# A change to a kernel

A Trainium2 kernel in Tile for eight cores. Each change is traced through the code before it is run; then its result is given, and at the end why.

## The inputs

From the reference program:

~~~python
D_MODEL = 2048
BATCH = 1
SEQ = 256
DEPTH = 2
HEAD_DIM = 128
N_A = DEPTH // 2
N_B = DEPTH - N_A
N_HEADS_A = 12
N_KV_A = 2
HPG_A = N_HEADS_A // N_KV_A
CMP_LEN = 32
CMP_STRIDE = 16
CMP_HIDDEN = 256
SLC_BLK = 64
N_SEL = 16
WIN_A = 512
Q_BLK_A = 64
DIL_CONFIGS = ((128, 1), (512, 4), (2048, 16))
N_DIL_GROUPS = len(DIL_CONFIGS)
DIL_HEADS = 4
N_KV_B = DIL_HEADS
Q_BLK_B = 128
N_MEM = 256
N_MEM_HEADS = 4
D_FF = -(-(8 * D_MODEL) // (3 * 256)) * 256
ROPE_THETA = 10000.0
EPS = 1e-6
NEG_INF = -1e30
TINY = 1e-30
A_Q = N_HEADS_A * HEAD_DIM
A_KV = 6 * N_KV_A * HEAD_DIM
A_GATE = 3 * N_HEADS_A
MEM_Q = N_MEM_HEADS * HEAD_DIM
A_IN = A_Q + A_KV + A_GATE + MEM_Q
A_OUT_IN = A_Q + MEM_Q
B_Q = N_DIL_GROUPS * DIL_HEADS * HEAD_DIM
B_IN = B_Q + MEM_Q
B_OUT_IN = DIL_HEADS * HEAD_DIM + MEM_Q
kernel_name = "yoco_nsa_dilated_mem_swiglu"
~~~

The reference program's inputs, by name, type and shape, before any split over the cores:

~~~text
x: bfloat16 [1, 256, 2048]
mem: bfloat16 [1, 256, 2048]
a_norm_attn: bfloat16 [1, 2048]
a_w_in: bfloat16 [1, 2048, 3620]
a_gate_bias: bfloat16 [1, 36]
a_cmp_pe_k: bfloat16 [1, 32, 128]
a_cmp_w1_k: bfloat16 [1, 4096, 256]
a_cmp_w2_k: bfloat16 [1, 256, 128]
a_cmp_pe_v: bfloat16 [1, 32, 128]
a_cmp_w1_v: bfloat16 [1, 4096, 256]
a_cmp_w2_v: bfloat16 [1, 256, 128]
a_norm_mem: bfloat16 [1, 2048]
a_w_mem_kv: bfloat16 [1, 2048, 1024]
a_w_out: bfloat16 [1, 2048, 2048]
a_norm_ffn: bfloat16 [1, 2048]
a_w_gate: bfloat16 [1, 2048, 5632]
a_w_up: bfloat16 [1, 2048, 5632]
a_w_down: bfloat16 [1, 5632, 2048]
kv_norm: bfloat16 [2048]
w_kv_shared: bfloat16 [2048, 1024]
b_norm_attn: bfloat16 [1, 2048]
b_w_in: bfloat16 [1, 2048, 2048]
b_norm_mem: bfloat16 [1, 2048]
b_w_mem_kv: bfloat16 [1, 2048, 1024]
b_w_out: bfloat16 [1, 1024, 2048]
b_norm_ffn: bfloat16 [1, 2048]
b_w_gate: bfloat16 [1, 2048, 5632]
b_w_up: bfloat16 [1, 2048, 5632]
b_w_down: bfloat16 [1, 5632, 2048]
final_norm: bfloat16 [2048]
~~~

## The kernel

This version passes the check below. Parts that the changes do not touch are left out, as marked.

~~~python
import numpy as np
import ml_dtypes
import concourse.bass as bass
from concourse import mybir
S8 = ("core_a", "core_b", "hbm")
BF = mybir.dt.bfloat16
H = mybir.dt.float16
HS = 1.0 / 16
F32 = mybir.dt.float32
ACT = mybir.ActivationFunctionType
OP = mybir.AluOpType
X = mybir.AxisListType.X
G8 = [list(range(8))]
D = 2048
KT = 16
T = 128
FF = 704
EPS = 1e-6
SCALE = 128 ** -0.5
TINY = 1e-30
NEG = -1e30
def input_shard_spec():
# ... lines 23 to 45 left out
def _consts():
# ... lines 47 to 51 left out
    for c in range(8):
        for h in range(2):
# ... lines 54 to 58 left out
            masks[c, 0:96, (MA0, MA1)[h]:(MA0, MA1)[h] + n] = np.tile(causal, (6, 1))
# ... lines 60 to 62 left out
            masks[c, 0:96, (MC0, MC1)[h]:(MC0, MC1)[h] + nb] = np.tile(cm, (6, 1))
# ... lines 64 to 82 left out
def kernel(tc, ins, outs):
    nc = tc.nc
    out = outs[0]
    V, A, P, PE = nc.vector, nc.scalar, nc.gpsimd, nc.tensor
# ... lines 87 to 94 left out
    with tc.sbuf_pool(name="sb", bufs=1) as sb, tc.sbuf_pool(name="wk", bufs=2) as wk, \
            tc.psum_pool(name="ps", bufs=1) as ps, tc.manual_schedule():
        SY = mybir.DependencyInfo(mybir.DependencyClass.Sync, mybir.DependencyReason.DATA)
        chain = []
        def ld(o, i):
            return nc.sync.dma_start(out=o, in_=i)
        def lds(o, i):
            return nc.scalar.dma_start(out=o, in_=i)
        depths = [3]
        def ldw(o, i):
            depth = depths[0]
            d = nc.sync.dma_start(out=o, in_=i)
            if len(chain) >= depth:
                tc.add_manual_dep(d.ins, chain[-depth].ins.name, SY, reason="paced load")
            chain.append(d)
            return d
        def bank(name, dt=F32):
            return ps.tile([128, 512 if dt == F32 else 1024], dt, name=name, tag="b", bufs=8)
        early2 = sb.tile([128, 2 * KT * FF], BF, name="early2", tag="wgu")
        xin = [early2[:, D * h:D * h + D] for h in range(2)]
        ident = sb.tile([128, 128], BF, name="ident")
        gsrc0 = sb.tile([16, 128], BF, name="gsrc0")
        gsrc = sb.tile([86, 128], BF, name="gsrc")
        cs = sb.tile([128, 2, 256], F32, name="cs")
        fl = sb.tile([128, 6], F32, name="fl")
        gnames = ("a_norm_attn", "a_norm_mem", "kv_norm", "b_norm_attn", "b_norm_mem", "a_norm_ffn", "b_norm_ffn", "final_norm")
        def ld_gain(i):
            n = gnames[i]
            v = ins[n] if n in ("kv_norm", "final_norm") else ins[n][0]
            o = 16 * i if i < 5 else 80 + 2 * (i - 5)
            ld(gsrc[o:o + (16 if i < 5 else 2), :], v.rearrange("(k p) -> k p", p=128))
        ld(xin[0], ins["x"][0, 0:128, :])
        lds(ident[:], id_d[:, :])
# ... lines 128 to 130 left out
        wkt = sb.tile([128, KT, 128], BF, name="wkt")
        ok_ = sp * 128 + ((sp + 2) // 8) * 256 + 1536
        ld(wkt[:], win[:, :, bass.ds(ok_, 128)])
        wv = sb.tile([128, KT, 64], BF, name="wv")
        ov = sp * 64 + (sp // 4) * 256 + 2304
        ld(wv[:], win[:, :, bass.ds(ov, 64)])
        pes = sb.tile([8, 128], BF, name="pes")
# ... lines 138 to 141 left out
        wq = sb.tile([128, KT, 256], BF, name="wq")
# ... lines 143 to 146 left out
        early = sb.tile([128, 6 * D], H, name="early", tag="wdown")
# ... lines 148 to 152 left out
        xo = wk.tile([128, 2, 256], BF, name="xo", tag="qc")
        w1 = sb.tile([128, 2, 4, 256], BF, name="w1")
        w2 = sb.tile([128, 2, 2, 128], BF, name="w2")
        for i, n in enumerate("kv"):
            ldw(w1[:, i], ins[f"a_cmp_w1_{n}"][0].rearrange("(l p) c -> p l c", p=128))
        wg = sb.tile([128, KT, 36], BF, name="wg")
# ... lines 159 to 161 left out
        wmem = [sb.tile([128, KT, 128], BF, name="wmema", tag="wmem"), sb.tile([128, KT, 128], BF, name="wmemb", tag="wkt")]
        def load_wmem(l):
            src = ins["ab"[l] + "_w_mem_kv"][0].rearrange("(k p) c -> p k c", p=128)
            for k in range(0, KT, 4):
                ldw(wmem[l][:, k:k + 4], src[:, k:k + 4])
                if l == 0 and k == 4:
                    ld_gain(6)
                    ld_gain(7)
        def load_wout(l):
            kt = 16 if l == "a" else 8
            t = sb.tile([128, kt, 256], BF, name=f"wout{l}", tag="wq")
            src = ins[f"{l}_w_out"][0].rearrange("(k p) c -> p k c", p=128)
            for k in range(0, kt, 4):
                ldw(t[:, k:k + 4], src[:, k:k + 4])
            return t
        GU = {}
        gu_off = {"X": 0, "G0": 384, "U0": 640, "G1": 896, "U1": 1152}
        def new_gu():
            t = sb.tile([128, 2 * KT * FF], BF, name="wgu", tag="wgu")
            for n, o in gu_off.items():
                c = 384 if n == "X" else 256
                GU[n] = t[:, KT * o:KT * (o + c)].rearrange("p (k c) -> p k c", k=KT)
        def gu_tile(mt, k):
            n, i = {0: ("G0", 0), 1: ("G0", 1), 2: ("G1", 0), 3: ("G1", 1), 4: ("X", 0), 5: ("X", 1), 6: ("X", 2),
                    7: ("U0", 0), 8: ("U0", 1), 9: ("U1", 0), 10: ("U1", 1)}[mt]
            return GU[n][:, k, 128 * i:128 * i + 128]
        def load_gu(l, *names):
            gs = ins[f"{l}_w_gate"][0].rearrange("(k p) c -> p k c", p=128)
            us = ins[f"{l}_w_up"][0].rearrange("(k p) c -> p k c", p=128)
            for n in names:
                parts = {"X": ((0, gs, 512, 192), (192, us, 0, 192)), "G0": ((0, gs, 0, 256),), "G1": ((0, gs, 256, 256),),
                         "U0": ((0, us, 192, 256),), "U1": ((0, us, 448, 256),)}[n]
                for k in range(0, KT, 4):
                    for o, src, c, w in parts:
                        ldw(GU[n][:, k:k + 4, o:o + w], src[:, k:k + 4, c:c + w])
        def load_dn(l):
            wdt = sb.tile([128, 6, D], BF, name=f"wdown{l}", tag="wdown")
            ds_ = ins[f"{l}_w_down"][0]
            for k in range(5):
                for j in range(2):
                    ldw(wdt[:, k, 1024 * j:1024 * j + 1024], ds_[128 * k:128 * k + 128, 1024 * j:1024 * j + 1024])
            ldw(wdt[0:64, 5, :], ds_[640:704, :])
            return wdt
        load_wmem(0)
        gb = sb.tile([1, 36], BF, name="gb")
        ld(gb[:], ins["a_gate_bias"][:, :])
        hm = sb.tile([96, 6], F32, name="hm")
        ld(hm[:], hm_d[:, :])
        masks = sb.tile([128, MEND], BF, name="masks")
# ... lines 211 to 219 left out
        identh = sb.tile([128, 128], H, name="identh")
        V.tensor_copy(identh[:], ident[:])
        ones_r = sb.tile([1, 128], BF, name="ones_r")
        V.memset(ones_r[:], 1.0)
        ones_c = sb.tile([128, 1], BF, name="ones_c")
        V.memset(ones_c[:], 1.0)
        mhalf = sb.tile([128, 1], F32, name="mhalf")
        V.memset(mhalf[:], -0.5)
        onesf = sb.tile([128, 128], F32, name="onesf")
        V.memset(onesf[:], 1.0)
        exp6 = sb.tile([32, 2, 96], F32, name="exp6")
# ... lines 231 to 233 left out
        def warm(n):
            p = bank("warm")
            for _ in range(n):
                PE.matmul(p[:, 0:512], lhsT=ident[:], rhs=ident[:].unsqueeze(1).to_broadcast([128, 4, 128]), start=True, stop=True)
        qpadb = [sb.tile([128, 16, 32], H, name=f"qpadb{h}") for h in range(2)]
# ... lines 239 to 241 left out
        g_at = sb.tile([128, 16], F32, name="g_at")
        def g_at_rows():
            tp = bank("tpg", BF)
            PE.transpose(tp[:, 0:16], gsrc0[:], ident[0:16, 0:16])
            V.tensor_copy(g_at[:], tp[:, 0:16])
        gains = sb.tile([128, 86], F32, name="gains")
        def gain_rows():
            tp = bank("tpg", BF)
            PE.transpose(tp[:, 0:86], gsrc[:], ident[0:86, 0:86])
            V.tensor_copy(gains[:], tp[:, 0:86])
        _, g_mem, g_kv, g_b, g_memb = (gains[:, 16 * i:16 * i + 16] for i in range(5))
        g_ffa, g_ffb, g_fin = (gains[:, 80 + 2 * i:82 + 2 * i] for i in range(3))
        def rope_base(i, h):
            t = wk.tile([128, 2, 128], F32, name="rt", tag="rt", bufs=4)
            tok = slice(128 * h, 128 * h + 128)
            P.tensor_scalar(out=t[:, 0], in0=cs[:, 0, tok], scalar1=fl[:, 2 * i:2 * i + 1], scalar2=fl[:, 2 * i + 1:2 * i + 2],
                            op0=OP.mult, op1=OP.add)
            P.tensor_scalar(out=t[:, 1], in0=cs[:, 1, tok], scalar1=fl[:, 2 * i:2 * i + 1], scalar2=None, op0=OP.mult)
            return t
        def rope_scale(t, rb):
            V.tensor_tensor(out=t[:], in0=t[:], in1=rb.unsqueeze(1).to_broadcast([128, 2, 128]), op=OP.mult)
        def bcast_col(col, dst):
            dgf = wk.tile([128, 128], F32, name="dgf", tag="rb", bufs=1)
            V.tensor_scalar(out=dgf[:], in0=ident[:], scalar1=col, scalar2=None, op0=OP.mult)
            p = bank("rbp")
            PE.matmul(p[:, 0:128], lhsT=onesf[:], rhs=dgf[:], start=True, stop=True)
            V.tensor_copy(dst, p[:, 0:128])
        xT = sb.tile([128, KT, 256], H, name="xT", tag="xT")
        xlo = early[:, 0:4096].rearrange("p (k t) -> p k t", k=KT)
        sqj = early[:, 4096:6144]
        mT0 = sb.tile([128, KT, 128], H, name="mT0", tag="h2_all1")
        mT1 = [sb.tile([128, 8, 128], H, name=f"mT1{j}", tag=f"dn{j}_all1") for j in range(2)]
        def mT(h, j):
            return mT0[:, 8 * j:8 * j + 8] if h == 0 else mT1[j][:]
        ctile = early[:, 6144:8192].bitcast(F32).rearrange("p (a t) -> p a t", a=4)
        hT = [sb.tile([128, 2, T], F32, name=f"hT{h}") for h in range(2)]
        rxb, rxc, xb, rta = {}, {}, {}, {}
        def prep_x(h):
            tok = slice(128 * h, 128 * h + 128)
            ss = wk.tile([128, 4], F32, name="ssx")
            if h == 0:
                V.scalar_tensor_tensor(out=sqj.rearrange("p (k t) -> p k t", k=KT), in0=xin[h].rearrange("p (k t) -> p k t", k=KT), scalar=1.0,
                                       in1=xin[h].rearrange("p (k t) -> p k t", k=KT), op0=OP.mult, op1=OP.mult, accum_out=ss[:, 0:1])
            banks = []
            for j in range(2):
                tpx = bank("tpx", BF).rearrange("p (k t) -> p k t", k=8)
                for k in range(8):
                    PE.transpose(tpx[:, k], xin[h][:, 128 * (8 * j + k):128 * (8 * j + k) + 128], ident[:])
                banks.append(tpx)
            if h == 0:
                g_at_rows()
            for k in range(KT):
                A.activation(out=xT[:, k, tok], in_=banks[k // 8][:, k % 8], func=ACT.Copy, scale=g_at[:, k:k + 1])
            xb[h] = (banks, ss)
        def prep_sq(h):
            A.activation(out=sqj.rearrange("p (k t) -> p k t", k=KT), in_=xin[h].rearrange("p (k t) -> p k t", k=KT), func=ACT.Square, accum_out=xb[h][1][:, 0:1])
        def prep_lo(h, k0, k1):
            tok = slice(128 * h, 128 * h + 128)
            for k in range(k0, k1):
                V.scalar_tensor_tensor(out=xlo[:, k, tok], in0=xb[h][0][k // 8][:, k % 8], scalar=g_at[:, k:k + 1], in1=xT[:, k, tok], op0=OP.mult, op1=OP.subtract)
        def prep_r1(h):
            ss = xb[h][1]
            rc_ = sb.tile([128, 1], F32, name=f"rxc{h}")
            V.tensor_scalar(out=ss[:, 1:2], in0=ss[:, 0:1], scalar1=1.0 / D, scalar2=EPS, op0=OP.mult, op1=OP.add)
            P.tensor_tensor(out=rc_[:], in0=ss[:, 1:2], in1=mhalf[:], op=OP.pow)
            rxc[h] = rc_
        def prep_r2(h):
            rb_ = wk.tile([128, 128], F32, name=f"rxb{h}", tag=f"r{h}", bufs=1)
            bcast_col(rxc[h][:], rb_[:])
            rxb[h] = rb_
            for t in rta[h]:
                rope_scale(t, rxb[h][:])
        def blend(pst, n, dst):
            tb = wk.tile([128, 256], H, name="blt", tag="blt", bufs=1)
            A.activation(out=tb[:, 0:n * 128], in_=pst, func=ACT.Copy)
            tq = bank("tpb", H)
            for i in range(n):
                PE.transpose(tq[:, 128 * i:128 * i + 128], tb[:, 128 * i:128 * i + 128], identh[:])
            V.tensor_scalar(out=dst, in0=tq[:, 0:n * 128], scalar1=fl[:, 5:6], scalar2=None, op0=OP.mult)
            V.scalar_tensor_tensor(out=dst, in0=tb[:, 0:n * 128], scalar=fl[:, 4:5], in1=dst, op0=OP.mult, op1=OP.add)
        def fold(t, g, dve=KT):
            for k in range(KT):
                if k < dve:
                    A.activation(out=t[:, k].bitcast(H), in_=t[:, k], func=ACT.Copy, scale=g[:, k:k + 1])
                else:
                    V.tensor_scalar(out=t[:, k].bitcast(H), in0=t[:, k], scalar1=g[:, k:k + 1], scalar2=None, op0=OP.mult)
                yield
        mshs = {}
        def mem_norm_a(h):
            tok = slice(128 * h, 128 * h + 128)
            src = memin[h]
            ss = wk.tile([128, 2], F32, name="ss")
            A.activation(out=sqj.rearrange("p (k t) -> p k t", k=KT), in_=src.rearrange("p (k t) -> p k t", k=KT), func=ACT.Square, accum_out=ss[:, 0:1])
            mshs[h] = ss
        def mem_norm_r(h):
            ss = mshs[h]
            V.tensor_scalar(out=ss[:, 1:2], in0=ss[:, 0:1], scalar1=1.0 / D, scalar2=EPS, op0=OP.mult, op1=OP.add)
            P.tensor_tensor(out=ss[:, 1:2], in0=ss[:, 1:2], in1=mhalf[:], op=OP.pow)
        def mem_norm_b(h):
            sh = memin[h].bitcast(H)
            V.tensor_scalar(out=sh, in0=memin[h], scalar1=mshs[h][:, 1:2], scalar2=None, op0=OP.mult)
        def mem_norm_c(h):
            tok = slice(128 * h, 128 * h + 128)
            sh = memin[h].bitcast(H)
            for j in range(2):
                tpx = bank("tph", H).rearrange("p (k t) -> p k t", k=8)
                for k in range(8):
                    PE.transpose(tpx[:, k], sh[:, 128 * (8 * j + k):128 * (8 * j + k) + 128], identh[:])
                A.activation(out=mT(h, j), in_=tpx, func=ACT.Copy)
        def mem_mm(l):
            p = bank("mkv")
            for k in range(KT):
                for h in range(2):
                    PE.matmul(p[:, 128 * h:128 * h + 128], lhsT=wmem[l][:, k].bitcast(H), rhs=mT(h, k // 8)[:, k % 8], start=(k == 0 and h == 0), stop=(k == KT - 1 and h == 1))
            return p
        def mem_kv(l, dst):
            blend(mem_mm(l)[:, 0:256], 2, dst)
        def rope(pst, n, tab):
            a = wk.tile([128, 2, 128], F32, name="ra", tag="ra")
            b = wk.tile([128, 2, 128], F32, name="rb", tag="rb", bufs=1)
            p3 = pst.rearrange("p (i t) -> p i t", i=n)
            co, si = (tab[:, j].unsqueeze(1).to_broadcast([128, n, 128]) for j in range(2))
            V.tensor_tensor(out=b[0:64, 0:n], in0=p3[64:128], in1=si[64:128], op=OP.mult)
            V.tensor_tensor(out=b[64:128, 0:n], in0=p3[0:64], in1=si[0:64], op=OP.mult)
            V.tensor_tensor(out=a[:, 0:n], in0=p3, in1=co, op=OP.mult)
            return a, b
        def bcast(cc, sem, o, i, **kw):
            inc = cc.remote_dma_broadcast_einops(o, i, remote_sem=sem, **kw)
            cc.wait_inc(sem, inc, acquire=[o])
        class Stat:
            def __init__(self, ssall, name):
                self.ss, self.name = ssall, name
            def a(self):
                p = bank("str")
                PE.matmul(p[:, 0:1], lhsT=self.ss, rhs=ones8[:, 0:1], start=True, stop=True)
                rc = wk.tile([128, 2], F32, name="rcs", tag="rc")
                V.tensor_scalar(out=rc[:, 0:1], in0=p[:, 0:1], scalar1=HS * HS / D, scalar2=HS * HS * EPS, op0=OP.mult, op1=OP.add)
                P.tensor_tensor(out=rc[:, 1:2], in0=rc[:, 0:1], in1=mhalf[:], op=OP.pow)
                self.dgf = wk.tile([128, 512], H, name="dgf", tag="xq", bufs=1)[:].bitcast(F32)[:, 0:128]
                V.tensor_scalar(out=self.dgf, in0=ident[:], scalar1=rc[:, 1:2], scalar2=None, op0=OP.mult)
            def b(self):
                self.r = wk.tile([128, 128], F32, name=self.name, tag="r" + self.name[-1], bufs=1)
                p = bank("rbp")
                PE.matmul(p[:, 0:128], lhsT=onesf[:], rhs=self.dgf, start=True, stop=True)
                V.tensor_copy(self.r[:], p[:, 0:128])
        def xtile(l, n, h, shape, dt=H):
            return sb.tile(shape, dt, name=f"{n}_all{l}{h}", tag=f"{n}_all{h}")
        def send_h(cc, sems, h, gain, dst, ssdst):
            hsrc = hT[h]
            hb = wk.tile([128, 2, T], H, name="hb", tag="hb", bufs=1)
            sqt = wk.tile([128, 2, T], BF, name="sqt", tag="sqt", bufs=1)
            if gain is None:
                V.tensor_scalar(out=hb[:], in0=hsrc[:], scalar1=HS, scalar2=None, op0=OP.mult)
            else:
                for f in range(2):
                    V.tensor_scalar(out=hb[:, f], in0=hsrc[:, f], scalar1=gain[:, f:f + 1], scalar2=HS, op0=OP.mult, op1=OP.mult)
            A.activation(out=sqt[:], in_=hsrc[:], func=ACT.Square)
            bcast(cc, sems[0], dst, hb[:], repeat="R p f t -> S p R f t")
            def sums():
                p = bank("sts")
                for f in range(2):
                    PE.matmul(p[0:1, 0:T], lhsT=ones_c[:], rhs=sqt[:, f], start=(f == 0), stop=(f == 1))
                s1 = wk.tile([1, T], F32, name="s1", tag="s1", bufs=1)
                A.activation(out=s1[:], in_=p[0:1, 0:T], func=ACT.Copy)
                bcast(cc, sems[1], ssdst, s1[:], repeat="R p f -> S (R p) f")
            return sums
        def out_proj(h, o, w, nh):
            p = bank("op")
            for f in range(2):
                for k in range(nh):
                    PE.matmul(p[:, 128 * f:128 * f + 128], lhsT=w[:, k, 128 * f:128 * f + 128], rhs=o[:, :, k, :], start=(k == 0), stop=(k == nh - 1))
            V.tensor_tensor(out=hT[h][:], in0=hT[h][:], in1=p[:, 0:256].rearrange("p (f t) -> p f t", f=2), op=OP.add)
        acts = {}
        def gu_gen(h, rhs, stat):
            act = wk.tile([128, 6, T], H, name="act", tag="act")
            acts[h] = act
            bk = {}
            slots = {5: "U0", 6: "U1", 7: "U2", 8: "U3", 0: "G0", 1: "G1", 2: "G2", 3: "G3", 9: "W0", 4: "W2", 10: "Z0"}
            def mm(mt):
                n, i = slots[mt]
                if n not in bk:
                    bk[n] = bank("gu" + n).rearrange("p (i t) -> p i t", i=4)
                o = bk[n][:, int(i)]
                for k in range(KT):
                    PE.matmul(o, lhsT=gu_tile(mt, k), rhs=rhs[:, k // 2, k % 2], start=(k == 0), stop=(k == KT - 1))
            lo, hi, al = slice(0, 64), slice(64, 128), slice(0, 128)
            def mulr(o, i, sl, n, dst, f32):
                rb = stat.r[sl].unsqueeze(1).to_broadcast([sl.stop - sl.start, n, 128])
                if f32:
                    V.tensor_tensor(out=o[dst], in0=i, in1=rb, op=OP.mult)
                else:
                    V.scalar_tensor_tensor(out=o[dst], in0=i, scalar=0.5 * HS, in1=rb, op0=OP.mult, op1=OP.mult)
            def gate(parts):
                gr = wk.tile([128, 2, T], F32, name="gr", tag="gr", bufs=2)
                for o, i, sl, n in parts:
                    mulr(gr[:, o:o + n], i, sl, n, sl, True)
                if len(parts) == 2:
                    V.tensor_scalar(out=gr[hi, 1], in0=stat.r[hi], scalar1=0.0, scalar2=None, op0=OP.mult)
                th = wk.tile([128, 2, T], F32, name="th", tag="th", bufs=1)
                A.activation(out=th[:], in_=gr[:], func=ACT.Tanh, scale=0.5)
                return gr, th
            def silu(out, g):
                V.scalar_tensor_tensor(out=out, in0=g[1][:], scalar=1.0, in1=g[0][:], op0=OP.add, op1=OP.mult)
            def new_ur():
                return wk.tile([128, 2, T], H, name="ur", tag="ur", bufs=1)
            mm(5)
            yield
            stat.a()
            mm(6)
            yield
            mm(4)
            yield
            stat.b()
            mm(0)
            yield
            mm(1)
            G, U, W = bk["G"], bk["U"], bk["W"]
            g0 = gate([(0, G[:, 0:2], al, 2)])
            yield
            mm(7)
            silu(g0[0][:], g0)
            g2 = gate([(0, W[:, 2:3], al, 1), (1, U[lo, 0:1], lo, 1)])
            yield
            mm(8)
            ur = new_ur()
            mulr(ur, U[hi, 0:2], hi, 2, lo, False)
            mulr(ur, U[lo, 1:3], lo, 2, hi, False)
            V.tensor_tensor(out=act[:, 0:2], in0=g0[0][:], in1=ur[:], op=OP.mult)
            silu(act[:, 4:6], g2)
            yield
            mm(2)
            yield
            mm(3)
            g1 = gate([(0, G[:, 2:4], al, 2)])
            ur = new_ur()
            mulr(ur, U[hi, 2:4], hi, 2, lo, False)
            mulr(ur[:, 0:1], U[lo, 3:4], lo, 1, hi, False)
            silu(g1[0][:], g1)
            yield
            mm(9)
            mulr(ur[:, 1:2], W[lo, 0:1], lo, 1, hi, False)
            V.tensor_tensor(out=act[:, 2:4], in0=g1[0][:], in1=ur[:], op=OP.mult)
            ur = new_ur()
            mulr(ur[:, 0:1], W[hi, 0:1], hi, 1, lo, False)
            yield
            mm(10)
            Z = bk["Z"]
            mulr(ur[:, 0:1], Z[lo, 0:1], lo, 1, hi, False)
            mulr(ur[:, 1:2], Z[hi, 0:1], hi, 1, lo, False)
            V.tensor_tensor(out=act[:, 4], in0=act[:, 4], in1=ur[:, 0], op=OP.mult)
            V.tensor_tensor(out=act[lo, 5], in0=act[lo, 5], in1=ur[lo, 1], op=OP.mult)
            yield
        def dn_gen(cc, dn, sems, h, wdt):
            act = acts[h]
            for f in range(2):
                part = wk.tile([128, 8, T], H, name="part", tag="part")
                for s4 in range(2):
                    p = bank("dn")
                    for ks in (range(4), (4,), (5,)):
                        for i in range(4):
                            c0 = 256 * (4 * s4 + i) + 128 * f
                            for k in ks:
                                kk = 128 if k < 5 else 64
                                PE.matmul(p[:, 128 * i:128 * i + 128], lhsT=wdt[0:kk, k, c0:c0 + 128], rhs=act[0:kk, k],
                                          start=(k == 0 and i == 0), stop=(k == 5 and i == 3))
                    o = part[:, 4 * s4:4 * s4 + 4].rearrange("p a t -> p (a t)")
                    if s4 == 0:
                        A.activation(out=o, in_=p[:], func=ACT.Copy)
                    else:
                        V.tensor_copy(o, p[:])
                        bcast(cc, sems[f], dn[f], part[:], rearrange="R p S t -> S p R t")
                    yield
        def dn_fin(dn, h):
            p = bank("df")
            for f in range(2):
                for rr in range(8):
                    PE.matmul(p[:, 128 * f:128 * f + 128], lhsT=identh[:], rhs=dn[f][:, rr], start=(rr == 0), stop=(rr == 7))
            V.scalar_tensor_tensor(out=hT[h][:], in0=p[:, 0:256].rearrange("p (f t) -> p f t", f=2), scalar=1.0 / HS, in1=hT[h][:], op0=OP.mult, op1=OP.add)
        def mem_attn(qpads, kvm, osend, nh0):
# ... lines 521 to 525 left out
            st = wk.tile([128, 4], F32, name="stm", tag="stm")
            V.reduce_max(out=st[:, 0:1], in_=sc[:, 0:256], axis=X)
            V.tensor_scalar(out=st[:, 1:2], in0=st[:, 0:1], scalar1=-SCALE, scalar2=None, op0=OP.mult)
            pm = wk.tile([128, 256], H, name="pmm", tag="pmm")
# ... lines 530 to 532 left out
            dg = wk.tile([128, 128], H, name="dgm", tag="dgm")
# ... lines 534 to 538 left out
            pts = wk.tile([128, 2, 128], H, name="ptsm", tag="ptsm")
# ... lines 540 to 560 left out
        ba["mem"] = sb.tile([128, 8, 256], H, name="mem_alla", tag="mem_all")
        def run(g):
            for _ in g:
                pass
        hsil = sb.tile([128, 2, 2, 2, NB], H, name="hsil")
        pe = sb.tile([128, 8], F32, name="pe")
        mss = [sb.tile([128, 256], H, name=f"ms{l}") for l in range(2)]
        gates = sb.tile([96, 2, 2, 3], F32, name="gates")
        with tc.collective(replica_groups=G8, shared_outs=[t[:] for t in ba.values()], sems=19) as cc:
# ... lines 570 to 578 left out
            def kv_mm(h):
                tok = slice(128 * h, 128 * h + 128)
                p = bank("kvp")
                for i, xx in enumerate((xT, xlo)):
                    for k in range(KT):
                        PE.matmul(p[:, 0:128], lhsT=wkt[:, k], rhs=xx[:, k, tok], start=(k == 0 and i == 0), stop=(k == KT - 1 and i == 1))
                for k in range(KT):
                    PE.matmul(p[:, 128:192], lhsT=xT[:, k, tok], rhs=wv[:, k], start=(k == 0), stop=(k == KT - 1))
                pkv[h] = p
            def kv_ev(h):
                p = pkv[h]
                kvs = wk.tile([128, 2, 128], H, name="kvs", tag="kvs")
                vs = wk.tile([128, 64], H, name="vs", tag="vs")
                a, b = rope(p[:, 0:128], 1, rta[h][0])
                V.tensor_tensor(out=a[:, 0], in0=a[:, 0], in1=b[:, 0], op=OP.add)
                A.activation(out=kvs[:, 0], in_=a[:, 0], func=ACT.Copy)
                A.activation(out=vs[:], in_=p[:, 128:192], func=ACT.Copy, scale=rxc[h][:])
                yield
                V.tensor_tensor(out=kvs[:, 1], in0=a[:, 0], in1=kvs[:, 0], op=OP.subtract)
                bcast(cc, next(sem), ba["kv", h][:], kvs[:], repeat="R p w f -> S p R w f")
                bcast(cc, next(sem), ba["v", h][:], vs[:], repeat="R p f -> S p R f")
            pqa = {}
            def q_mm(h, heads=(0, 1)):
                tok = slice(128 * h, 128 * h + 128)
                if 0 in heads:
                    pqa[h] = bank("qp")
                p = pqa[h]
                for i in heads:
                    for j, xx in enumerate((xT, xlo)):
                        for k in range(KT):
                            PE.matmul(p[:, 128 * i:128 * i + 128], lhsT=wq[:, k, 128 * i:128 * i + 128], rhs=xx[:, k, tok], start=(k == 0 and j == 0), stop=(k == KT - 1 and j == 1))
            def q_ev(h):
                p = pqa[h]
                qs = wk.tile([128, 8, 2, 2, 16], H, name="qs", tag="qs")
                a, b = rope(p[:, 0:256], 2, rta[h][1])
                V.tensor_tensor(out=a[:], in0=a[:], in1=b[:], op=OP.add)
                a4 = a[:].rearrange("p i (s t) -> p i s t", s=8)
                qv = qs[:].rearrange("p s w i t -> p w i s t")
                A.activation(out=qv[:, 0], in_=a4, func=ACT.Copy)
                yield
                V.tensor_tensor(out=qv[:, 1], in0=a4, in1=qv[:, 0], op=OP.subtract)
                bcast(cc, next(sem), ba["q", h][:], qs[:].rearrange("p s w i t -> p s (w i) t"), rearrange="R p S i t -> S p R i t")
            def gate_mm():
                xq = wk.tile([128, KT, 32], H, name="xq", tag="xq", bufs=1)
                for h in range(2):
                    V.tensor_tensor(out=xq[:, :, 16 * h:16 * h + 16], in0=xT[:, :, bass.ds(vp * 16 + 128 * h, 16)],
                                    in1=rxb[h][:, bass.ds(vp * 16, 16)].unsqueeze(1).to_broadcast([128, KT, 16]), op=OP.mult)
                p = bank("gps")
                for k in range(KT):
                    PE.matmul(p[0:32, 0:36], lhsT=xq[:, k], rhs=wg[:, k], start=(k == 0), stop=False)
                PE.matmul(p[0:32, 0:36], lhsT=ones_r[0:1, 0:32], rhs=gb[:], start=False, stop=True)
                g16 = wk.tile([32, 36], F32, name="g16", tag="g16", bufs=1)
                V.tensor_copy(g16[:], p[0:32, 0:36])
                return g16
            def gate_ev(g16):
                p = bank("gps2")
                for h in range(2):
                    PE.matmul(p[0:96, 36 * h:36 * h + 36], lhsT=exp6[:, h], rhs=g16[:], start=True, stop=True)
                gm = wk.tile([96, 4, 6, 3], F32, name="gm", tag="gm", bufs=1)
                V.tensor_tensor(out=gm[:], in0=p[0:96, 0:72].rearrange("p (g h b) -> p g h b", g=4, h=6),
                                in1=hm[:].unsqueeze(1).unsqueeze(3).to_broadcast([96, 4, 6, 3]), op=OP.mult)
                gt = gates[:].rearrange("p h g b -> p (h g) b")
                V.reduce_sum(out=gt, in_=gm[:].rearrange("p g h b -> p g b h"), axis=X)
                A.activation(out=gt, in_=gt, func=ACT.Tanh, scale=0.5)
                V.tensor_scalar(out=gt, in0=gt, scalar1=1.0, scalar2=0.5, op0=OP.add, op1=OP.mult)
            def comp_hid(h):
                kv = ba["kv", h]
                nb, b0 = (7, 0) if h == 0 else (8, 7)
                V.tensor_tensor(out=ctile[:, :, 128 * h:128 * h + 128], in0=kv[:, 0:4, 0], in1=kv[:, 0:4, 1], op=OP.add)
                xs = wk.tile([128, 4, 4, 8], H, name="xs", tag="xs", bufs=1)
# ... lines 649 to 660 left out
                hs = wk.tile([128, 64], H, name="hs", tag="hs", bufs=1)
# ... lines 662 to 665 left out
            def attn_a(h):
# ... lines 667 to 670 left out
                qc = wk.tile([128, 2, 16, 16], H, name="qc", tag="qc")
                for w in range(2):
                    V.tensor_copy(qc[:, w].rearrange("p (r i) t -> p r (i t)", i=2), qa[:, :, 2 * w:2 * w + 2].rearrange("p r i t -> p r (i t)"))
                    V.tensor_copy(qpad[h][:, w, :, 0:16], qc[:, w, 12:16])
                nb, b0 = (7, 0) if h == 0 else (8, 7)
                nblk = NB0 if h == 0 else NB
                kvt = [ba["kv", i] for i in range(nk)]
                moff = (MA0, MA1)[h]
# ... lines 679 to 681 left out
                for g in range(2):
                    sc = bank("sca")
                    PE.matmul(sc[0:96, 0:2 * n], lhsT=ident[0:96, 0:96], rhs=masks[0:96, moff:moff + n].unsqueeze(1).to_broadcast([96, 2, n]), start=True, stop=False)
                    for br in range(2):
                        for kt in range(nk):
                            o = br * n + kt * 128
                            for a_, b_ in ((0, 0), (0, 1), (1, 0)):
                                PE.matmul(sc[0:96, o:o + 128], lhsT=ql[g][a_], rhs=kvt[kt][:, 4 + 2 * br + g, b_], start=False, stop=(br == 1 and kt == nk - 1 and a_ == 1))
                    scs.append(sc)
                yield
                st = wk.tile([96, 24], F32, name="sta", tag="sta")
# ... lines 693 to 697 left out
                th = wk.tile([128, 64], F32, name="thc", tag="thc", bufs=1)
# ... lines 699 to 711 left out
                kc = wk.tile([128, 2, 16], H, name="kc", tag="kc")
                vc = wk.tile([16, 256], H, name="vc", tag="vc")
# ... lines 714 to 725 left out
                prt = wk.tile([96, 2, 2, 256], H, name="pr", tag="prt")
                pc = wk.tile([96, 2, 16], H, name="pc", tag="pc")
# ... lines 728 to 740 left out
                for g in range(2):
                    dg = wk.tile([96, 3, 96], H, name="dg", tag="dg")
# ... lines 743 to 750 left out
                    pq = wk.tile([128, 4, 96], H, name="pts", tag="pts")
# ... lines 752 to 754 left out
                pcs = wk.tile([16, 192], H, name="pcs", tag="pcs", bufs=1)
# ... lines 756 to 767 left out
            osa = [sb.tile([128, 16, 16], H, name=f"osend{h}") for h in range(2)]
            def attn_a_mem(h):
                yield from mem_attn([qpad[h][:, 0], qpad[h][:, 1]], ba["mem"], osa[h], 12)
            def steps(g, n):
                for _ in range(n):
                    next(g)
            def weave(main, side, every):
                for i, _ in enumerate(main):
                    if i % every == every - 1:
                        next(side, None)
# ... lines 778 to 782 left out
            prep_lo(1, 4, 5)
            run(e)
            q_mm(0)
            prep_sq(1)
# ... lines 787 to 792 left out
            prep_r2(1)
            run(e)
            mem_norm_a(1)
            mem_norm_r(0)
# ... lines 797 to 799 left out
            mem_norm_b(0)
            run(e)
            gain_rows()
            tp = bank("tpp", BF)
# ... lines 804 to 806 left out
            mem_norm_r(1)
            fm = fold(wmem[0], g_mem, 7)
            steps(fm, 4)
            mem_norm_c(0)
            comp_hid(0)
            a0, a1, m0, m1 = attn_a(0), attn_a(1), attn_a_mem(0), attn_a_mem(1)
            next(a0)
            warm(8)
            steps(fm, 3)
            e = q_ev(1)
            next(e)
            mem_norm_b(1)
            run(e)
            mem_norm_c(1)
            steps(fm, 9)
            g16 = gate_mm()
            gate_ev(g16)
            pm = mem_mm(0)
            comp_hid(1)
            next(a0)
            blend(pm[:, 0:256], 2, mss[0][:])
            bcast(cc, next(sem), ba["mem"][:], mss[0][:], repeat="R p f -> S p R f")
            next(a0)
            next(a1)
            next(a0)
            next(m0)
            next(m0)
            next(a1)
            next(a0)
            next(m0)
            for h in range(2):
                tpx = bank("tpx", BF).rearrange("p (k t) -> p k t", k=8)
                for f in range(2):
                    PE.transpose(tpx[:, f], xo[:, h, 128 * f:128 * f + 128], ident[:])
                V.tensor_copy(hT[h][:], tpx[:, 0:2])
            run(a0)
            next(m0)
            run(m0)
            bcast(cc, next(sem), ba["o", 0][:], osa[0][:], repeat="R p n t -> S p R n t")
            next(a1)
            warm(6)
            rtb = [(rope_base(2, h), rope_base(0, h)) for h in range(2)]
            wdna = load_dn("a")
            ld(masks[:, MB0:], mk_d[bass.ds(sp, 1)].rearrange("a p f -> p (a f)")[:, MB0:])
            winb = sb.tile([128, KT, 256], BF, name="winb", tag="xT")
            for k in range(0, KT, 4):
                ldw(winb[:, k:k + 4], ins["b_w_in"][0].rearrange("(k p) c -> p k c", p=128)[:, k:k + 4])
            wkvb = sb.tile([128, KT, 128], BF, name="wkvb", tag="wkt")
            for k in range(0, KT, 4):
                ldw(wkvb[:, k:k + 4], ins["w_kv_shared"].rearrange("(k p) c -> p k c", p=128)[:, k:k + 4])
            next(m1)
            out_proj(0, ba["o", 0], wouta, 16)
            fs = send_h(cc, [next(sem), next(sem)], 0, g_ffa, ba["hg", 0][:], ba["ss", 0][:])
            fs()
            next(a1)
            next(m1)
            sA = [Stat(ba["ss", h][:], f"rA{h}") for h in range(2)]
            G = gu_gen(0, ba["hg", 0], sA[0])
            steps(G, 1)
            next(a1)
            next(m1)
            steps(G, 1)
            run(a1)
            next(m1)
            steps(G, 1)
            run(m1)
            bcast(cc, next(sem), ba["o", 1][:], osa[1][:], repeat="R p n t -> S p R n t")
            steps(G, 4)
            out_proj(1, ba["o", 1], wouta, 16)
            fs = send_h(cc, [next(sem), next(sem)], 1, g_ffa, ba["hg", 1][:], ba["ss", 1][:])
            next(G)
            fs()
            fm = fold(wmem[1], g_memb, 8)
            fq = fold(winb, g_b, 8)
            for _ in G:
                for f in (fm, fm, fm, fm, fq, fq):
                    next(f, None)
            run(fm)
            mem_kv(1, mss[1][:])
            woutb = load_wout("b")
            dna = [ba["dn", 0, f] for f in range(2)]
            fk = fold(wkvb, g_kv, 8)
            for _ in dn_gen(cc, [t[:] for t in dna], [next(sem), next(sem)], 0, wdna):
                for f in (fq, fq, fk, fk, fk):
                    next(f, None)
            G = gu_gen(1, ba["hg", 1], sA[1])
            for _ in range(3):
                next(G)
                next(fk, None)
            dn_fin(dna, 0)
            fs = send_h(cc, [next(sem), next(sem)], 0, None, ba["h2", 0][:], ba["ss2", 0][:])
            run(fq)
            run(fk)
            load_gu("b", "X")
            next(G)
            fs()
            steps(G, 2)
            load_gu("b", "G0")
        bb = {}
        for f in range(2):
            bb["dna", f] = xtile("a", f"dn{f}", 1, [128, 8, T])
        bb["h2a"] = xtile("a", "h2", 1, [128, 8, 2, T])
        bb["ss2a"] = xtile("a", "ss2", 1, [8, T], F32)
        bb["o"] = sb.tile([128, 2, 8, 8, 16], H, name="o_allb", tag="w1")
        for h in range(2):
            bb["q", h] = xtile("b", "q", h, [128, 8, 2, 16])
            bb["kv", h] = sb.tile([128, 8, 128], H, name=f"kv_allb{h}", tag=f"dn{h}_all0")
            bb["hg", h] = sb.tile([128, 8, 2, T], H, name=f"hg_allb{h}", tag=f"o_all{h}")
            bb["ss", h] = sb.tile([8, T], F32, name=f"ss_allb{h}", tag=f"ss_all{h}")
            bb["dn", h] = sb.tile([128, 2, 8, T], H, name=f"dn_allb{h}", tag=f"kv_all{h}")
            bb["h2", h] = sb.tile([128, 8, 2, T], H, name=f"h2_allb{h}", tag=("hg_all0", "h2_all0")[h])
            bb["ss2", h] = sb.tile([8, T], F32, name=f"ss2_allb{h}", tag=("ss2_all0", "ss2_b1")[h])
        bb["mem"] = sb.tile([128, 8, 256], H, name="mem_allb", tag="mem_all")
        sB = [Stat(ba["ss2", 0][:], "rB0"), Stat(bb["ss2a"][:], "rB1")]
        h2a = [ba["h2", 0], bb["h2a"]]
        pk, pq = {}, {}
        def mm_k(h):
            hin = h2a[h]
            pk[h] = bank("kvb")
            for k in range(KT):
                PE.matmul(pk[h][:, 0:128], lhsT=wkvb[:, k].bitcast(H), rhs=hin[:, k // 2, k % 2], start=(k == 0), stop=(k == KT - 1))
        def mm_q(h):
            hin = h2a[h]
            pq[h] = bank("qb")
            for i in range(2):
                for k in range(KT):
                    PE.matmul(pq[h][:, 128 * i:128 * i + 128], lhsT=winb[:, k, 128 * i:128 * i + 128].bitcast(H), rhs=hin[:, k // 2, k % 2], start=(k == 0), stop=(k == KT - 1))
        def ev_k(h):
            tk = rtb[h][0]
            rope_scale(tk, sB[h].r[:])
            a, b = rope(pk[h][:, 0:128], 1, tk)
            V.tensor_tensor(out=a[:, 0], in0=a[:, 0], in1=b[:, 0], op=OP.add)
            kvs = wk.tile([128, 128], H, name="kvsb", tag="kvs")
            blend(a[:, 0], 1, kvs[:])
            bcast(cc, next(sem), bb["kv", h][:], kvs[:], repeat="R p f -> S p R f")
        def ev_q(h):
            tq = rtb[h][1]
            rope_scale(tq, sB[h].r[:])
            qs = wk.tile([128, 8, 2, 16], H, name="qs", tag="qs")
            a, b = rope(pq[h][:, 0:256], 2, tq)
            V.tensor_tensor(out=qs[:].rearrange("p s i t -> p i s t"), in0=a[:].rearrange("p i (s t) -> p i s t", s=8),
                            in1=b[:].rearrange("p i (s t) -> p i s t", s=8), op=OP.add)
            bcast(cc, next(sem), bb["q", h][:], qs[:], rearrange="R p S i t -> S p R i t")
        def attn_b(h):
# ... lines 951 to 954 left out
            os_ = sb.tile([128, 8, 16], H, name=f"osendb{h}")
# ... lines 956 to 958 left out
            st = wk.tile([128, 16], F32, name="stb", tag="stb")
# ... lines 960 to 974 left out
            pr = wk.tile([128, 3, 256], H, name="prb", tag="prt")
# ... lines 976 to 981 left out
            dg = wk.tile([128, 128], H, name="dgm", tag="dgm")
# ... lines 983 to 989 left out
            pts = wk.tile([128, 2, 128], H, name="ptsm", tag="ptsm")
            A.activation(out=pts[:].rearrange("p a b -> p (a b)")[:, 0:n], in_=pt[:, 0:n], func=ACT.Copy)
            next(ma)
            po = bank("pod")
            for hh in range(4):
                for kt in range(nk):
                    PE.matmul(po[:, 16 * hh:16 * hh + 16], lhsT=kvt[kt][:, 4 + hh, :], rhs=pts[:, kt, 32 * hh:32 * hh + 16], start=(kt == 0), stop=(kt == nk - 1))
            yield
            for _ in ma:
                pass
            V.tensor_copy(os_[:, 0:4, :].rearrange("p a b -> p (a b)"), po[:, 0:64])
            bcast(cc, next(sem), bb["o"][:, h], os_[:], repeat="R p n t -> S p R n t")
        mm_k(0)
        sB[0].a()
        next(G)
        with tc.collective(replica_groups=G8, shared_outs=[t[:] for t in bb.values()], sems=23) as cc:
            sem = iter(cc.sems)
            sB[0].b()
            mm_q(0)
            ev_k(0)
            next(G)
            ev_q(0)
            load_gu("b", "U0")
            next(G)
            bcast(cc, next(sem), bb["mem"][:], mss[1][:], repeat="R p f -> S p R f")
            next(G)
            b0, b1 = attn_b(0), attn_b(1)
            next(b0)
            run(G)
            next(b0)
            load_gu("b", "G1", "U1")
            dnat = [bb["dna", f] for f in range(2)]
            Dn = dn_gen(cc, [t[:] for t in dnat], [next(sem), next(sem)], 1, wdna)
            next(Dn)
            next(b0)
            next(Dn)
            next(b0)
            next(Dn)
            run(b0)
            next(Dn)
            out_proj(0, bb["o"][:, 0], woutb, 8)
            fs = send_h(cc, [next(sem), next(sem)], 0, g_ffb, bb["hg", 0][:], bb["ss", 0][:])
            wdnb = load_dn("b")
            dn_fin(dnat, 1)
            fs()
            fs = send_h(cc, [next(sem), next(sem)], 1, None, bb["h2a"][:], bb["ss2a"][:])
            warm(4)
            fs()
            warm(4)
            sF = [Stat(bb["ss", h][:], f"rA{h}") for h in range(2)]
            G = gu_gen(0, bb["hg", 0], sF[0])
            steps(G, 1)
            mm_k(1)
            sB[1].a()
            next(G)
            sB[1].b()
            mm_q(1)
            ev_k(1)
            next(G)
            ev_q(1)
            next(G)
            next(b1)
            next(G)
            next(b1)
            steps(G, 2)
            next(b1)
            next(G)
            next(b1)
            next(G)
            run(b1)
            run(G)
            out_proj(1, bb["o"][:, 1], woutb, 8)
            fs = send_h(cc, [next(sem), next(sem)], 1, g_ffb, bb["hg", 1][:], bb["ss", 1][:])
            dnb = [[bb["dn", h][:, f] for f in range(2)] for h in range(2)]
            Dn = dn_gen(cc, dnb[0], [next(sem), next(sem)], 0, wdnb)
            next(Dn)
            fs()
            run(Dn)
            G = gu_gen(1, bb["hg", 1], sF[1])
            steps(G, 4)
            dn_fin(dnb[0], 0)
            fs = send_h(cc, [next(sem), next(sem)], 0, g_fin, bb["h2", 0][:], bb["ss2", 0][:])
            next(G)
            fs()
            run(G)
            Dn = dn_gen(cc, dnb[1], [next(sem), next(sem)], 1, wdnb)
            def final(h):
                p = bank("str")
                PE.matmul(p[:, 0:1], lhsT=bb["ss2", h][:], rhs=ones8[:, 0:1], start=True, stop=True)
                rc = wk.tile([128, 2], F32, name="rc", tag="rc")
                V.tensor_scalar(out=rc[:, 0:1], in0=p[:, 0:1], scalar1=HS * HS / D, scalar2=HS * HS * EPS, op0=OP.mult, op1=OP.add)
                P.tensor_tensor(out=rc[:, 1:2], in0=rc[:, 0:1], in1=mhalf[:], op=OP.pow)
                for j in range(2):
                    tpx = bank("tpf", H).rearrange("p (k t) -> p k t", k=8)
                    for k in range(8):
                        kk = 8 * j + k
                        PE.transpose(tpx[:, k], bb["h2", h][:, kk // 2, kk % 2], identh[:])
                    o = wk.tile([128, 1024], BF, name="fo", tag="part")[:]
                    i_ = tpx.rearrange("p a b -> p (a b)")
                    if j == 0:
                        A.activation(out=o, in_=i_, func=ACT.Copy, scale=rc[:, 1:2])
                    else:
                        V.tensor_scalar(out=o, in0=i_, scalar1=rc[:, 1:2], scalar2=None, op0=OP.mult)
                    nc.sync.dma_start(out=out[0, 128 * h:128 * h + 128, 1024 * j:1024 * j + 1024], in_=o)
            steps(Dn, 2)
            final(0)
            run(Dn)
            dn_fin(dnb[1], 1)
            fs = send_h(cc, [next(sem), next(sem)], 1, g_fin, bb["h2", 1][:], bb["ss2", 1][:])
            fs()
            final(1)
~~~

## The check

Each version is built for the chip and then run in the instruction-level simulator with its race detector on. The run must end, and the outputs must be finite and agree with the reference within bounds. A version can fail by a data race, a semaphore race, a deadlock, NaN or inf, wrong values, a read of memory that it has not written, or a refusal by the build. The simulator fills memory that was never written with NaN and refuses most reads of bytes that still belong to an earlier tile. Tile gives a tile its slot at its first write; tiles of one tag take their slots in the order in which the code first writes them, while other ready work may be reordered; a deadlock over slots is found when the kernel is built.

## Change 1, to the kernel above

~~~diff
--- before.py
+++ after.py
@@ -321,7 +321,7 @@
             V.scalar_tensor_tensor(out=dst, in0=tb[:, 0:n * 128], scalar=fl[:, 4:5], in1=dst, op0=OP.mult, op1=OP.add)
         def fold(t, g, dve=KT):
             for k in range(KT):
-                if k < dve:
+                if k < dve or (dve == 0 and k % 2 == 0):
                     A.activation(out=t[:, k].bitcast(H), in_=t[:, k], func=ACT.Copy, scale=g[:, k:k + 1])
                 else:
                     V.tensor_scalar(out=t[:, k].bitcast(H), in0=t[:, k], scalar1=g[:, k:k + 1], scalar2=None, op0=OP.mult)
@@ -460,9 +460,9 @@
             yield
             mm(7)
             silu(g0[0][:], g0)
+            yield
+            mm(8)
             g2 = gate([(0, W[:, 2:3], al, 1), (1, U[lo, 0:1], lo, 1)])
-            yield
-            mm(8)
             ur = new_ur()
             mulr(ur, U[hi, 0:2], hi, 2, lo, False)
             mulr(ur, U[lo, 1:3], lo, 2, hi, False)
@@ -862,30 +862,33 @@
             next(m1)
             sA = [Stat(ba["ss", h][:], f"rA{h}") for h in range(2)]
             G = gu_gen(0, ba["hg", 0], sA[0])
-            steps(G, 1)
+            fm = fold(wmem[1], g_memb, 0)
+            fq = fold(winb, g_b, 0)
+            def gstep(n, *fs_):
+                for _ in range(n):
+                    next(G)
+                    for f in fs_:
+                        next(f, None)
+            gstep(1, fm)
             next(a1)
             next(m1)
-            steps(G, 1)
+            gstep(1, fm)
             run(a1)
             next(m1)
-            steps(G, 1)
+            gstep(1, fm, fm)
             run(m1)
             bcast(cc, next(sem), ba["o", 1][:], osa[1][:], repeat="R p n t -> S p R n t")
-            steps(G, 4)
+            gstep(4, fm, fm, fm)
             out_proj(1, ba["o", 1], wouta, 16)
             fs = send_h(cc, [next(sem), next(sem)], 1, g_ffa, ba["hg", 1][:], ba["ss", 1][:])
-            next(G)
+            run(fm)
+            gstep(1, fq, fq)
             fs()
-            fm = fold(wmem[1], g_memb, 8)
-            fq = fold(winb, g_b, 8)
-            for _ in G:
-                for f in (fm, fm, fm, fm, fq, fq):
-                    next(f, None)
-            run(fm)
+            gstep(3, fq, fq, fq)
             mem_kv(1, mss[1][:])
             woutb = load_wout("b")
             dna = [ba["dn", 0, f] for f in range(2)]
-            fk = fold(wkvb, g_kv, 8)
+            fk = fold(wkvb, g_kv, 0)
             for _ in dn_gen(cc, [t[:] for t in dna], [next(sem), next(sem)], 0, wdna):
                 for f in (fq, fq, fk, fk, fk):
                     next(f, None)
@@ -1038,7 +1041,7 @@
             warm(4)
             sF = [Stat(bb["ss", h][:], f"rA{h}") for h in range(2)]
             G = gu_gen(0, bb["hg", 0], sF[0])
-            steps(G, 1)
+            steps(G, 2)
             mm_k(1)
             sB[1].a()
             next(G)
@@ -1049,13 +1052,12 @@
             ev_q(1)
             next(G)
             next(b1)
-            next(G)
             next(b1)
-            steps(G, 2)
+            steps(G, 1)
             next(b1)
-            next(G)
+            steps(G, 1)
             next(b1)
-            next(G)
+            steps(G, 1)
             run(b1)
             run(G)
             out_proj(1, bb["o"][:, 1], woutb, 8)
~~~

### Trace

1. The hunks, in order.
 - `fold`: with `dve == 0`, even k goes to ScalarE and odd k to VectorE; bytes written are the same.
 - `gu_gen`: the `g2` gate moves behind the yield and `mm(8)`; tags "gr" (bufs=2), "th" (bufs=1), banks U and W.
 - Phase A: `fm` and `fq` are created earlier and stepped through `gstep`; buffers `wmem[1]` (tag "wkt") and `winb` (tag "xT").
 - `fk` is built with `dve` 0; buffer `wkvb`.
 - Phase B: `steps(G, 1)` becomes `steps(G, 2)` before `mm_k(1)` and `sB[1].a()`; tag "xq" (bufs=1), PSUM tag "b".
 - Phase B: the `b1` and `G` calls after `ev_q(1)` are regrouped.

2. `fold` with `dve=0`: k=0 satisfies `dve == 0 and k % 2 == 0`, so ScalarE takes it; k=1 takes `V.tensor_scalar`; k=15 is VectorE. Input and output are SBUF slices of 128 two-byte elements in one place, with a [128,1] fp32 scale, on operations that both branches already contain. The old calls with 7 and 8 are unaffected by the new clause, since `dve` is not 0 there. Every k is written exactly once.

3. The moved gate: does `mm(8)` disturb what `g2` reads? `slots` puts 8 at "U3", while `g2` reads `W[:, 2:3]` and `U[lo, 0:1]`. `mm(8)` starts with `start=True` in bank U; by the Trainium skill's PSUM page that clears has-written bits over the bank's quadrants, not data, and groups U0 to U2 have already stopped. Data in U0 survives. The bank conflict between the PE write and the VectorE read is ordered by Tile's bank tracking.
 For "th": `silu(g0[0][:], g0)` reads the only slot before `g2` requests it. For "gr": g0 and g2 take two slots, as in the old order. `silu(act[:, 4:6], g2)` still follows `g2`. The yield total stays 11.

4. Phase A counts. `G` is advanced 1+1+1+4+1+3 = 11 times, equal to its 11 yields, so no StopIteration; nothing follows the eleventh yield. `fm` is advanced 1, 1, 2, then 4×3 = 12, total 16, so all of `wmem[1]` is folded before `mem_kv(1, ...)`; `run(fm)` then only finishes it. `fq` gets 2+9 = 11, then 2 in each of the 4 `dn_gen` trips, with `next(f, None)` covering the excess. `fk` gets 12, then 3, then `run(fk)`. All folds precede `mm_k(0)` and `mm_q(0)`.

5. Could the earlier folds stall VectorE or ScalarE for ever? `wmem[1]` shares tag "wkt" with `wkvb`, and the `wkvb` loads are written before `fm`. Those loads wait on the sync queue for `mem_mm(1)`. The `load_wmem(1)` call is not among the printed lines; it must lie in the left-out stretch before them, so its timing is not guessed at. The `winb` loads stand ahead of `wkvb` on the sync queue, so the first `fq` steps do not need `wkvb`. `mem_mm(1)` needs only folds already issued. From the printed lines no cycle appears here.

6. Phase B, `steps(G, 2)`. Segment 1 of `gu_gen` is `mm(5)`. Segment 2 is `stat.a()`, `mm(6)`. Segment 3 is `mm(4)`. Segment 4 is `stat.b()`, `mm(0)`. Here `stat` is `sF[0]`.
 `Stat.a` writes `self.dgf = wk.tile([128, 512], H, name="dgf", tag="xq", bufs=1)`; `Stat.b` is its reader, in `PE.matmul(p[:, 0:128], lhsT=onesf[:], rhs=self.dgf, ...)`. One slot, so two Stats may not both hold a written `dgf`.

7. Old order by hand: `mm(5)`; `sB[1].a()` writes dgf_B; `next(G)` runs `sF[0].a()`, whose dgf_F write waits for dgf_B's release; PE goes on through `mm(6)`; `sB[1].b()` reads dgf_B, which is already written, and frees the slot; dgf_F is then written; a later segment runs `sF[0].b()`. VectorE waits on a PE instruction that needs nothing from the blocked write. That order is live.

8. New order by hand:
 - `steps(G, 2)`: `mm(5)`, then `sF[0].a()` writes dgf_F into the slot, then `mm(6)`.
 - `mm_k(1)`.
 - `sB[1].a()`: the VectorE write of dgf_B needs the slot, hence the release of dgf_F, whose reader is the matmul in `sF[0].b()`.
 - `next(G)`: segment 3, only `mm(4)`.
 - `sB[1].b()`: a PE matmul reading dgf_B.
 - `mm_q(1)`, `ev_k(1)`.
 - `next(G)`: segment 4, where `sF[0].b()` stands.
 So sF.b waits behind sB.b on PE, sB.b waits for dgf_B, and dgf_B waits for sF.b.

9. Can reordering break this circle? `sF[0].b()` has a ready operand, dgf_F, and might be hoisted above `sB[1].b()`. Its target is `p = bank("rbp")`, a PSUM tile of tag "b", and `sB[1].b()` also writes a `bank("rbp")` of tag "b", written earlier in the code. Tiles of one tag are first written in code order, so sF's bank cannot be first written before sB's bank. The eight "b" slots do not alter that order. Nor can dgf_B go ahead of dgf_F, for the same reason on tag "xq". Moreover the pools stand under `tc.manual_schedule()`. The circle holds on every allowed order.

10. Does another release of dgf_F exist? Its only printed accessors are the `V.tensor_scalar` in `a` and the matmul in `b`; release depends on all accessors. The other "xq" user, `gate_mm`, finished in phase A. `sB[0].a()` and `sB[0].b()` are paired before this point, and so are the `sA` Stats: `sA[1].b()` falls in segment 4, before `sB[0].a()`. The clash is confined to sF[0] and sB[1].

11. The last regrouping: `G` now receives 2+1+1+1+1+1+1 = 8 steps before `run(b1)`, below 11, and `b1` keeps four `next` calls and its `run`. `attn_b` is partly left out, so its internal banks are not judged. No new name appears.

12. Weighing: the fold and gate changes close on their printed lines. The finding is a slot cycle over tag "xq" with bufs=1: `sB[1].a()` now comes between `sF[0].a()` and `sF[0].b()`, while `sB[1].b()` also precedes `sF[0].b()`. It does not depend on timing, and it arises when slots are assigned, before any value could be compared. The forecast is that the build reports a deadlock.

Verdict before the run: it deadlocks (chance of passing: 4 in 100).

### Result

The version deadlocked.

~~~text
concourse.bass_interp.DeadlockException: Deadlock detected!
Tile dgf_2467 (needed by I-2468, InstTensorScalarPtr from kernel.py::381) is waiting for a slot of tag 'xq' of pool 'wk' (bufs=1); all of that tag's slots are held by dgf_2427.
If the tiles on a line above must be live at the same time, raise bufs= for their tag or give some of them another tag.
Core 0, ins I-2488, InstMatmult from kernel.py::385 deadlocked waiting for instruction I-2468, InstTensorScalarPtr from kernel.py::381 to complete in instruction I-2488
Core 0, ins I-2489, InstTensorCopy from kernel.py::386 deadlocked waiting for instruction I-2488, InstMatmult from kernel.py::385 to complete in instruction I-2489
Core 0, ins I-2489, InstTensorCopy from kernel.py::386 deadlocked waiting for instruction I-2468, InstTensorScalarPtr from kernel.py::381 to start in instruction I-2489
Core 0, ins I-2491, InstMatmult from kernel.py::936 deadlocked waiting for instruction I-2488, InstMatmult from kernel.py::385 to start in instruction I-2491
Core 0, ins I-2492, InstMatmult from kernel.py::936 deadlocked waiting for instruction I-2491, InstMatmult from kernel.py::936 to start in instruction I-2492
Core 0, ins I-2492, InstMatmult from kernel.py::936 deadlocked waiting for instruction I-2488, InstMatmult from kernel.py::385 to start in instruction I-2492
Core 0, ins I-2493, InstMatmult from kernel.py::936 deadlocked waiting for instruction I-2492, InstMatmult from kernel.py::936 to start in instruction I-2493
Core 0, ins I-2494, InstMatmult from kernel.py::936 deadlocked waiting for instruction I-2488, InstM
~~~

## Trying a fix

Step 8 found this circle: dgf_2467, written by I-2468, is `sB[1]`'s; dgf_2427, holding the one "xq" slot, is `sF[0]`'s; I-2488 is the matmul of `sB[1].b()`. The message is cut. Repair: `sF[0].b()` before `sB[1].a()`, keeping `mm(6)` early and adding no space.

~~~diff
--- before.py
+++ after.py
@@ -1044,4 +1044,5 @@
             steps(G, 2)
             mm_k(1)
+            steps(G, 2)
             sB[1].a()
             next(G)
@@ -1049,7 +1050,5 @@
             mm_q(1)
             ev_k(1)
-            next(G)
             ev_q(1)
-            next(G)
             next(b1)
             next(b1)
~~~

Segments 3 and 4 now precede `sB[1].a()`, so `sF[0].b()` frees "xq" before the second `dgf` asks for it. `G` still stands at five steps before the first `next(b1)` and eight before `run(b1)`. Banks U, W and G live across `ev_k(1)` and `ev_q(1)`, beside kvb, qb and one scratch bank, which stays under eight. A later fault in the regrouped `b1` calls, whose body is partly left out, is the main remaining risk. Chance of passing: 86 in 100.

The patched version passed the check.

The run confirms that closing `sF[0]`'s pair before `sB[1].a()` ends the deadlock; the patched version was not run on a chip. The patch cures the fault. It gives up `G`'s steps after `ev_k(1)` and after `ev_q(1)`: `mm(0)` and `mm(1)` now stand ahead of `mm_q(1)` on the tensor engine, where change 1 had already put `mm(4)`. A second slot for "xq" is another place to mend, if SBUF has room; it was not tried.

## Why change 1 failed

The deciding rule is the message's own: a tile whose tag has all its slots held must wait for a release. With `steps(G, 1)` the kernel before the change wrote `sB[1]`'s `dgf` first, and `sB[1].b()` could free it without needing anything from `sF[0]`. Only code order protected these lines.

On a chip. The build stops while the instructions are being ordered, so no program exists and nothing reaches a chip.

The trace in hindsight. The forecast was right, and for the right cause. Steps 8 and 9 decided it, and step 7 correctly found the old order live.

Step 2 is false in "SBUF slices of 128 two-byte elements": that holds for `wmem[1]` and `wkvb`, but `winb` is `[128, KT, 256]`, so `fq` folds 256 elements per k. Its "old calls with 7 and 8" is loose too: the change turns all three printed calls with 8 into 0, and only the call with 7 is left. Nothing hung on either.

Recounted and right: 11 yields, 16 advances of `fm`, 11 of `fq` before the `dn_gen` trips, 8 of `G` before `run(b1)`, a count that the patch keeps.

Step 5 leaned on the left-out `load_wmem(1)` call, step 11 on `attn_b`. The patched version passes with the fold and gate moves and the regrouped `b1` calls in place, which settles those doubts for the simulator, though no run tested these hunks alone.

To carry over. When a generator step is moved across another user of a `bufs=1` tag, list each tile's first write and last read in the new order. If a second tile's write falls between them, check that nothing the first tile's last read waits for, through its operands or its engine's order, waits in turn for that write. Here the second tile's reader, queued ahead of the first tile's reader on the same engine, did.
